# A change to a kernel

A Trainium2 kernel in raw Bass. Each change is traced through the code before it is run; then its result is given, and at the end why.

## The inputs

From the reference program:

~~~python
D_MODEL = 1024
BATCH = 1
SEQ = 128
DEPTH = 2
DEC_BATCH = 1
DEC_SEQ = 512
PAST_LEN = 128
GRID_W = 64
HGRN_HEADS = 8
HGRN_DK = 128
HGRN_DV = 128
HGRN_WIDTH = HGRN_HEADS * HGRN_DK
HGRN_CHUNK = 64
ATTN_HEADS = 16
KV_HEADS = 4
HEAD_DIM = 64
ATTN_WIDTH = ATTN_HEADS * HEAD_DIM
KV_WIDTH = KV_HEADS * HEAD_DIM
Q_BLOCK = 128
ATTN_SCALE = HEAD_DIM ** -0.5
ROPE_THETA = 10000.0
PEER_HEADS = 8
PEER_KEY_DIM = 256
PEER_HALF = PEER_KEY_DIM // 2
N_KEYS = 128
N_EXPERTS = N_KEYS * N_KEYS
PEER_TOPK = 16
PEER_BLOCK = 128
DEEPNORM_ALPHA = (2 * DEPTH) ** 0.25
DEEPNORM_BETA = (8 * DEPTH) ** -0.25
EPS = 1e-6
IN_SIZES = (HGRN_WIDTH, HGRN_WIDTH, HGRN_WIDTH, HGRN_WIDTH, HGRN_WIDTH, ATTN_WIDTH, KV_WIDTH, KV_WIDTH, D_MODEL, D_MODEL)
IN_COLS = sum(IN_SIZES)
IN_OFFSETS = tuple(np.cumsum(IN_SIZES)[:-1].tolist())
kernel_name = 'hybrid_hgrn2_gqa_peer_diffusion_step'
_drawn_inputs = setup_inputs
def setup_inputs(seed: int = 0) -> dict:
    key = jax.random.key(seed)
    ks = jax.random.split(key, 26)
    def nrm(k, shape, s):
        return jax.random.normal(k, shape, jnp.float32) * s
    D = D_MODEL
    return {
        'x_prompt': nrm(ks[0], (BATCH, SEQ, D), 1.0),
        'x_sample': nrm(ks[1], (DEC_BATCH, DEC_SEQ, D), 1.0),
        'cache_attn_k': nrm(ks[2], (DEC_BATCH, DEPTH, PAST_LEN, KV_HEADS, HEAD_DIM), 1.0),
        'cache_attn_v': nrm(ks[3], (DEC_BATCH, DEPTH, PAST_LEN, KV_HEADS, HEAD_DIM), 1.0),
        'state_hgrn': nrm(ks[4], (DEC_BATCH, DEPTH, 2, HGRN_HEADS, HGRN_DK, HGRN_DV), 0.5),
        'c': nrm(ks[5], (DEC_BATCH, D), 1.0),
        'c_ctx': nrm(ks[6], (D,), 1.0),
        'w_mod': nrm(ks[7], (DEPTH, D, 6 * D), 0.5 * D ** -0.5),
        'b_mod': nrm(ks[8], (DEPTH, 6 * D), 0.02),
        'w_in': nrm(ks[9], (DEPTH, D, IN_COLS), D ** -0.5),
        'hgrn_lb_logits': nrm(ks[10], (2, DEPTH, HGRN_WIDTH), 0.1),
        'hgrn_norm_g': 1.0 + nrm(ks[11], (DEPTH, HGRN_DV), 0.02),
        'q_norm_g': 1.0 + nrm(ks[12], (DEPTH, HEAD_DIM), 0.02),
        'k_norm_g': 1.0 + nrm(ks[13], (DEPTH, HEAD_DIM), 0.02),
        'w_branch_rec': nrm(ks[14], (DEPTH, HGRN_WIDTH, D), HGRN_WIDTH ** -0.5),
        'w_branch_att': nrm(ks[15], (DEPTH, ATTN_WIDTH, D), ATTN_WIDTH ** -0.5),
        'w_out': nrm(ks[16], (DEPTH, D, D), DEEPNORM_BETA * D ** -0.5),
        'ln1_g': 1.0 + nrm(ks[17], (DEPTH, D), 0.02),
        'ln1_b': nrm(ks[18], (DEPTH, D), 0.02),
        'ln2_g': 1.0 + nrm(ks[19], (DEPTH, D), 0.02),
        'ln2_b': nrm(ks[20], (DEPTH, D), 0.02),
        'peer_w_query': nrm(ks[21], (DEPTH, D, PEER_HEADS * PEER_KEY_DIM), D ** -0.5),
        'peer_sub_keys': nrm(ks[22], (DEPTH, PEER_HEADS, 2, N_KEYS, PEER_HALF), PEER_HALF ** -0.5),
        'peer_u': nrm(ks[23], (DEPTH, N_EXPERTS, D), D ** -0.5),
        'peer_v': nrm(ks[24], (DEPTH, N_EXPERTS, D), DEEPNORM_BETA),
    }
def setup_inputs(seed=0):
    import zlib
    import numpy as np
    out = dict(_drawn_inputs(seed))
    spreads = {}
    factors = {'cache_attn_k': 8.0,
     'cache_attn_v': 8.0,
     'state_hgrn': 8.0,
     'hgrn_norm_g': 8.0,
     'q_norm_g': 8.0,
     'k_norm_g': 7.553}
    for name, (base, spread) in spreads.items():
        noise = np.random.default_rng([zlib.crc32(name.encode()), seed]).standard_normal(out[name].shape)
        drawn = base * np.exp(spread * noise) if base else spread * noise
        out[name] = __import__('jax').numpy.asarray(drawn.astype(out[name].dtype))
    for name, factor in factors.items():
        out[name] = (out[name] * factor).astype(out[name].dtype)
    return out
~~~

## The kernel

This version passes the check below. Parts that the changes do not touch are left out, as marked.

~~~python
from contextlib import ExitStack
import numpy as np
import concourse.bass as bass
from concourse import mybir
F32 = mybir.dt.float32
U32 = mybir.dt.uint32
U8 = mybir.dt.uint8
ALU = mybir.AluOpType
ACT = mybir.ActivationFunctionType
AX = mybir.AxisListType
P = 128
DEPTH = 2
D = 1024
KD = D // P
NT = 5
T = NT * P
LAT = T - P
HALF = T // 2
HEADS = 8
KV = 4
HD = 64
QH = 16
# ... lines 23 to 29 left out
CB = 512
ALPHA = float((2 * DEPTH) ** 0.25)
EPS = 1e-6
SCALE = HD ** -0.5
# ... lines 34 to 36 left out
ROWS = 8
# ... lines 38 to 46 left out
def build(nc, ins, outs):
    with ExitStack() as ctx:
        def sb(name, shape, dt=F32):
            return ctx.enter_context(nc.sbuf_tensor(name, shape, dt))
        def sem(name):
            return ctx.enter_context(nc.semaphore(name))
        x = sb("x", [P, NT, D])
        ring = sb("ring", [P, 2, KD, CB])
        ident = sb("ident", [P, P])
        cos = sb("cos", [P, NT - 1, 32])
        sin = sb("sin", [P, NT - 1, 32])
# ... lines 58 to 60 left out
        bmod = sb("bmod", [P, DEPTH, 48])
        modv = sb("modv", [P, 48, 2])
        cond = sb("cond", [P, KD, 2])
        rows_g = sb("rows_g", [P, DEPTH, P + 2 * HD])
# ... lines 65 to 67 left out
        small = sb("small", [P, 256])
        layer_base = sb("layer_base", [P, 1])
        hT = sb("hT", [P, KD, T])
        late = sb("late", [P, 8192])
        arena = sb("arena", [P, 23552])
        banks = ctx.enter_context(nc.psum_tensor("banks", [P, 8, 512], F32))
        def pair(b, n=T):
            return banks[:, b:b + 2, :].rearrange("p a n -> p (a n)")[:, 0:n]
        def halves(b):
            return banks[:, b:b + 2, 0:HALF]
        class Region:
            def __init__(self, base, at=0):
                self.base, self.at = base, at
            def take(self, n):
                self.at += n
                assert self.at <= self.base.shape[1], (self.at, self.base.shape)
# ... lines 84 to 89 stand in the diff
        hq, hv, hk0, hk1, ksum, sc = (reg.take(T) for _ in range(6))
        hk = [hk0, hk1]
        sig = [reg.take(T) for _ in range(2)]
        gl = [r3(reg.take(NT * 129), 129) for _ in range(2)]
        pre = [r3(reg.take(NT * 129), 129) for _ in range(2)]
        E = [reg.take(T) for _ in range(2)]
        X = [reg.take(T) for _ in range(2)]
        qdec = [reg.take(T) for _ in range(2)]
# ... lines 98 to 121 stand in the diff
        sgB = [reg.take(HALF) for _ in range(2)]
        y1 = reg.take(HALF)
        y2 = reg.take(HALF)
# ... lines 125 to 134 left out
        reg = Region(late, 6144)
# ... lines 136 to 150 left out
        w_free = [sem(f"w_free{s}") for s in range(2)]
        bank_free = [sem(f"bank_free{b}") for b in range(8)]
        to_act = [sem(f"to_act{b}") for b in range(8)]
# ... lines 154 to 159 stand in the diff
        v_ready, ksum_ready, tot_ready = sem("v_ready"), sem("ksum_ready"), sem("tot_ready")
        dif_ready = [sem(f"dif_ready{b}") for b in range(2)]
        exp_ready = [sem(f"exp_ready{b}") for b in range(2)]
        e_free = [sem(f"e_free{b}") for b in range(2)]
        x_ready = [sem(f"x_ready{b}") for b in range(2)]
        kdt_ready, sc_ready, state_ready = sem("kdt_ready"), sem("sc_ready"), sem("state_ready")
        hnew_ready, hnew_sent = sem("hnew_ready"), sem("hnew_sent")
# ... lines 167 to 180 stand in the diff
        var_ready, std_ready = sem("var_ready"), sem("std_ready")
# ... lines 182 to 187 left out
        row_free = [sem(f"row_free{j}") for j in range(ROWS)]
        dots_ready, gelu_ready, wv_ready = sem("dots_ready"), sem("gelu_ready"), sem("wv_ready")
        acc_zero, acc_seen, acc_done = sem("acc_zero"), sem("acc_seen"), sem("acc_done")
        acc_free = sem("acc_free")
# ... lines 192 to 208 left out
        def _(sp):
            with sp.Fori(0, DEPTH * NB // 2) as i:
                for s in range(2):
                    sp.wait_ge(w_free[s], 1)
                    sp.sem_inc(w_free[s], -1)
# ... lines 214 to 219 left out
                         ).then_inc(stored, 16)
# ... lines 221 to 228 stand in the diff
            nc.gpsimd.memset(layer_base[:], 0.0)
            pool.wait_ge(init, INIT)
            with pool.Fori(0, DEPTH) as l:
# ... lines 232 to 237 left out
                with pool.Fori(0, HEADS) as h:
                    pool.wait_ge(pre_ready, 2)
                    pool.sem_inc(pre_ready, -2)
                    for n, (d, s) in enumerate(units):
# ... lines 242 to 244 left out
                        pool.wait_ge(e_free[n % 2], 1)
                        pool.sem_inc(e_free[n % 2], -1)
# ... lines 247 to 250 left out
                    for n, (d, to_end) in enumerate([(0, 0), (0, 1), (1, 1), (1, 0)]):
                        base = pre[d][:, :, 1 - d:129 - d]
                        ref = pre[d][:, :, 128 * to_end:128 * to_end + 1].to_broadcast([P, NT, P])
                        pool.wait_ge(e_free[n % 2], 1)
                        pool.sem_inc(e_free[n % 2], -1)
                        nc.gpsimd.tensor_tensor(r3(E[n % 2], P), base, ref, ALU.subtract
                                                ).then_inc(dif_ready[n % 2], 1)
# ... lines 258 to 269 stand in the diff
                pool.wait_ge(sk_arrived, 1)
                pool.sem_inc(sk_arrived, -1)
                nc.gpsimd.tensor_copy(skT, ring[:, B_SK % 2].rearrange("p k (a n) -> p (k a) n", n=NKEYS)[:, 0:16])
                pool.drain().then_inc(sk_ready, 1)
                pool.drain().then_inc(w_free[B_SK % 2], 1)
                phase_barrier(pool, "pool")
                with pool.Fori(0, NT) as t:
                    pool.wait_ge(idx_ready, 1)
                    pool.sem_inc(idx_ready, -1)
                    for table in ("peer_u", "peer_v"):
                        with pool.Fori(0, SLOTS // ROWS) as i:
                            for r in range(0, ROWS, STAGED):
                                for j in range(r, r + STAGED):
                                    pool.wait_ge(row_free[j], 1)
                                    pool.sem_inc(row_free[j], -1)
# ... lines 285 to 298 left out
        def _(act):
# ... lines 300 to 314 left out
            def square_root(n):
                act.wait_ge(var_ready, 1)
                act.sem_inc(var_ready, -1)
                nc.scalar.activation(small[:, 0:n], small[:, 0:n], ACT.Sqrt).then_inc(std_ready, 1)
            with act.Fori(0, DEPTH) as l:
                phase_barrier(act, "act")
                for k in range(KD):
# ... lines 322 to 324 left out
                    nc.scalar.activation(hT[:, k, 0:P], banks[:, b, 0:P], ACT.Identity,
                                         bias=modv[:, SH1 * 8 + k, 0:1], scale=modv[:, SC1 * 8 + k, 0:1]
# ... lines 327 to 337 left out
                with act.Fori(0, HEADS) as h:
# ... lines 339 to 345 left out
                    for d in range(2):
# ... lines 347 to 349 left out
                        nc.scalar.activation(hk[d].rearrange("p (a n) -> p a n", a=2), halves(b), ACT.Sigmoid,
                                             scale=-1.0).then_inc(kneg_ready, 1)
# ... lines 352 to 357 left out
                    for d in range(2):
                        c = bass.ds((l * 2 + d) * HEADS + h, 1)
                        nc.scalar.activation(gl[d][:, :, 1:129], r3(sig[d], P), ACT.Ln,
                                             bias=lbf[:, c], scale=omlb[:, c]).then_inc(log_ready, 1)
# ... lines 362 to 383 left out
                    for d in range(2):
                        act.dma_start(outs[4][bass.ds((l * 2 + d) * HEADS + h, 1)].rearrange("a p n -> p (a n)"),
                                      hnew[:, d, :]).then_inc(hnew_sent, 16)
                    act.wait_ge(to_act[4], 1)
                    act.sem_inc(to_act[4], -1)
                    nc.scalar.activation(osq, pair(4), ACT.Square).then_inc(osq_ready, 1)
# ... lines 390 to 395 left out
                act.dma_start(kpast, ins["cache_k"][bass.ds(l, 1)].rearrange("a p n -> p (a n)")).then_inc(past_full, 16)
                act.dma_start(vpast, ins["cache_v"][bass.ds(l, 1)].rearrange("a p n -> p (a n)")).then_inc(past_full, 16)
                for g in range(3 * NT):
                    b = g % 8
                    c = (1024, 0, 512)[g // NT]
# ... lines 401 to 410 stand in the diff
                for kp in range(2):
                    act.wait_ge(to_act[2 * kp], 1)
# ... lines 413 to 457 stand in the diff
                with act.Fori(0, KD):
                    for f in range(2):
                        act.wait_ge(sg_free[f], 1)
                        act.sem_inc(sg_free[f], -1)
# ... lines 462 to 501 left out
                def peer_act(t, more):
# ... lines 503 to 512 left out
                    for first, count, mine in ((0, TURNS_A, ALL_ROWS), (TURNS_A, TURNS - TURNS_A, PE_ROWS)):
                        with act.Fori(0, count) as i:
                            for n, j in enumerate(mine):
                                act.wait_ge(diag_used, 1)
                                act.sem_inc(diag_used, -1)
                                nc.scalar.activation(diag[n % DIAGS], ident[:], ACT.Copy,
                                                     scale=wv[:, bass.ds((i + first) * ROWS + j, 1)]
# ... lines 520 to 531 left out
        def _(pe):
# ... lines 533 to 547 left out
            def at(b, t):
                return banks[:, b + t // 4, t % 4 * P:(t % 4 + 1) * P]
# ... lines 550 to 558 left out
            with pe.Fori(0, DEPTH) as l:
                with pe.Fori(0, B_GATE // 2):
                    for s in range(2):
                        pe.wait_ge(w_full[s], 16)
# ... lines 563 to 574 stand in the diff
                    pe.wait_ge(bank_free[4 + b], 1)
                    pe.sem_inc(bank_free[4 + b], -1)
                    nc.tensor.transpose(banks[:, 4 + b, 0:P], x[:, 0, k * P:(k + 1) * P], ident[:]
# ... lines 578 to 582 left out
                    last.then_inc(to_dve[b], 1)
# ... lines 584 to 665 left out
                for g in range(3 * NT):
# ... lines 667 to 671 left out
                    if g % NT == NT - 1:
# ... lines 673 to 680 stand in the diff
                    for t in range(NT + 1):
                        src = qkv[:, t, 1024 + kp * P:1024 + (kp + 1) * P] if t < NT else kpast[:, kp * P:(kp + 1) * P]
                        last = nc.tensor.transpose(at(2 * kp, t), src, ident[:])
# ... lines 684 to 746 stand in the diff
                        s = (B_MIX + n) % 2
                        pe.wait_ge(w_full[s], 16)
                        pe.sem_inc(w_full[s], -16)
                        for f in range(2):
                            for c, rhs in enumerate([hT, hT, orecT, oattT]):
# ... lines 752 to 758 left out
                                last.then_inc((to_act if c < 2 else to_dve)[b], 1)
                        pe.drain().then_inc(w_free[s], 1)
# ... lines 761 to 817 left out
                with pe.Fori(0, NT) as t:
# ... lines 819 to 843 left out
                    pe.drain().then_inc(acc_free, 1)
# ... lines 845 to 847 left out
        def _(dve):
# ... lines 849 to 851 left out
            m = r3(small[:, 0:16], 8)
            V.tensor_tensor(m, z[0], z[1], ALU.max)
# ... lines 854 to 859 stand in the diff
            V.tensor_copy(masks[:].rearrange("p n i -> p (n i)"), arena[:, 0:(2 * NL + 1) * P])
# ... lines 861 to 868 left out
            V.tensor_scalar(lbf[:, 16:32], lbf[:, 16:32], LOG_FLOOR, None, ALU.add).then_inc(lb_ready, 1)
            dve.drain()
            def inverse_root(n):
                dve.drain().then_inc(var_ready, 1)
                dve.wait_ge(std_ready, 1)
                dve.sem_inc(std_ready, -1)
                V.reciprocal(small[:, 0:n], small[:, 0:n])
                dve.drain()
# ... lines 877 to 913 left out
            with dve.Fori(0, DEPTH) as l:
                with dve.Fori(0, B_GATE // 2) as i:
# ... lines 916 to 925 stand in the diff
                                    1.0, None, ALU.add)
                phase_barrier(dve, "dve")
                for k in range(KD):
                    b = k % 4
                    dve.wait_ge(to_dve[b], 1)
                    dve.sem_inc(to_dve[b], -1)
                    V.tensor_scalar(hT[:, k, P:T], banks[:, b, :], modv[:, SC1 * 8 + k, 1:2],
                                    modv[:, SH1 * 8 + k, 1:2], ALU.mult, ALU.add).then_inc(bank_free[b], 1)
                phase_barrier(dve, "dve")
                phase_barrier(dve, "dve")
                with dve.Fori(0, HEADS) as h:
# ... lines 937 to 1001 left out
                    V.tensor_tensor(r3(o1, P), r3(pair(4), P), small[:, 0:NT].unsqueeze(2).to_broadcast([P, NT, P]),
                                    ALU.mult).then_inc(bank_free[4], 1)
                    dve.drain()
                    V.tensor_tensor(r3(o1, P), r3(o1, P), rows_g[:, bass.ds(l, 1), 0:P].to_broadcast([P, NT, P]),
                                    ALU.mult)
                    dve.drain()
# ... lines 1008 to 1067 stand in the diff
                        dve.wait_ge(sg_ready[f], 1)
                        dve.sem_inc(sg_ready[f], -1)
                        dve.wait_ge(to_dve[4 * f + 2], 1)
                        dve.sem_inc(to_dve[4 * f + 2], -1)
                        V.tensor_tensor(y1, banks[:, 4 * f + 2, 0:HALF], sgA[f], ALU.mult
                                        ).then_inc(bank_free[4 * f + 2], 1)
                        dve.wait_ge(to_dve[4 * f + 3], 1)
                        dve.sem_inc(to_dve[4 * f + 3], -1)
                        V.tensor_tensor(y2, banks[:, 4 * f + 3, 0:HALF], sgB[f], ALU.mult
                                        ).then_inc(bank_free[4 * f + 3], 1)
                        dve.drain().then_inc(sg_free[f], 1)
# ... lines 1079 to 1145 left out
                def peer_dve(t, more):
                    ht = h2[:, bass.ds(t, 1), :].rearrange("p a n -> p (a n)")
                    with dve.Fori(0, TURNS) as i:
                        for j in range(ROWS):
                            dve.wait_ge(row_full[j], (((l * NT + t) * 2) * TURNS + i + 1) * 16)
                            V.scalar_tensor_tensor(grow[j], grow[j], 1.0, ht, ALU.mult, ALU.mult,
                                                   accum_out=av[:, bass.ds(i * ROWS + j, 1)]
# ... lines 1153 to 1206 left out
def rotary_tables():
# ... lines 1208 to 1210 left out
    return [np.ascontiguousarray(f(ang).astype(np.float32).reshape(NT - 1, P, 32).transpose(1, 0, 2))
            for f in (np.cos, np.sin)]
def layout(inputs):
    a = {k: np.asarray(v) for k, v in inputs.items()}
# ... lines 1215 to 1221 stand in the diff
    def block(w):
        return w.reshape(KD, P, CB).transpose(1, 0, 2).reshape(P, KD * CB)
# ... lines 1224 to 1238 left out
    cos, sin = rotary_tables()
# ... lines 1240 to 1273 left out
~~~

## The check

Each version is built for the chip and then run in the instruction-level simulator with its race detector on. The run must end, and the outputs must be finite and agree with the reference within bounds. A version can fail by a data race, a semaphore race, a deadlock, NaN or inf, wrong values, a read of memory that it has not written, or a refusal by the build. The simulator fills memory that was never written with NaN and refuses most reads of bytes that still belong to an earlier tile. The race detector takes semaphore waits and drains, with what follows from them, as order. Queue order serves between TensorE's matmuls and transposes, except in the row-tile case below; on another engine it does not order a compute instruction's write after an earlier compute instruction's read, whatever the distance. It also counts as data races, when nothing orders them, two engines on one PSUM bank and 32-partition quadrant, reads included; two matmuls from different row tiles of one tiling mode into one bank and quadrant; and two Pool instructions in which different Q7 cores both read or both write the same 16 partitions, the cores being counted from each operand's start partition. A wait on an engine's compute instruction covers its earlier compute instructions. Most reads of SBUF or PSUM bytes last written under another tensor's name are refused, padding included.

## Change 1, to the kernel above

~~~diff
--- before.py
+++ after.py
@@ -84,6 +84,7 @@
                 return self.base[:, self.at - n:self.at]
         def r3(ap, b):
             return ap.rearrange("p (a b) -> p a b", b=b)
+        modrows = arena[0:2, 0:6 * D]
         sgate = r3(arena[:, 0:5120], D)
         orecT = r3(arena[:, 5120:10240], T)
         reg = Region(arena, 10240)
@@ -98,24 +99,26 @@
         reg2 = Region(late)
         kdT = [reg2.take(T) for _ in range(2)]
         S = [r3(reg2.take(4 * P), P) for _ in range(2)]
-        hnew = r3(reg2.take(2 * P), P)
         o1 = reg2.take(T)
         osq = reg2.take(T)
         tot = r3(reg2.take(2 * NT), NT)
+        hnew = r3(late[:, 7936:8192], P)
         oattT = r3(arena[:, 0:5120], T)
         reg = Region(arena, 10240)
         qkv = r3(reg.take(NT * 1536), 1536)
         KT = r3(reg.take(2 * 768), 768)
         kpast = reg.take(256)
         vpast = reg.take(256)
-        qstage = r3(reg.take(T), P)
-        qTs = reg.take(T)
+        qTs = [reg.take(T) for _ in range(2)]
         pr = [reg.take(T) for _ in range(2)]
-        PTc = [reg.take(P) for _ in range(2)]
         reg2 = Region(late)
-        PT = [r3(reg2.take(NT * LAT), LAT) for _ in range(2)]
-        nt1 = reg2.take(1280)
-        nt2 = reg2.take(1280)
+        PT = [r3(reg2.take(T), P) for _ in range(2)]
+        onorm = reg2.take(T)
+        qstage = [r3(reg2.take(T), P) for _ in range(2)]
+        nt1 = reg2.take(NT * CB)
+        nt2 = arena[:, 0:NT * CB]
+        low = [small[:, 128 + 10 * b:138 + 10 * b] for b in range(2)]
+        psum = [small[:, 148 + 10 * b:158 + 10 * b] for b in range(2)]
         yT = r3(arena[:, 10240:15360], T)
         reg = Region(arena, 15360)
         sgA = [reg.take(HALF) for _ in range(2)]
@@ -154,6 +157,7 @@
         to_dve = [sem(f"to_dve{b}") for b in range(8)]
         left = {e: sem(f"left_{e}") for e in ("pe", "act", "dve")}
         enter = {e: sem(f"enter_{e}") for e in ("pe", "act", "dve")}
+        modrows_ready = sem("modrows_ready")
         heads_set = sem("heads_set")
         s0_full = sem("s0_full")
         kneg_ready, log_ready, pre_ready = sem("kneg_ready"), sem("log_ready"), sem("pre_ready")
@@ -167,14 +171,14 @@
         osq_ready, ms_ready, rms_ready = sem("osq_ready"), sem("ms_ready"), sem("rms_ready")
         o1_ready = sem("o1_ready")
         qkv_ready, past_full = sem("qkv_ready"), sem("past_full")
-        qkn_pool, qkn_pe, qkn_act = sem("qkn_pool"), sem("qkn_pe"), sem("qkn_act")
+        qkn_pool, kn_pe, kn_act = sem("qkn_pool"), sem("kn_pe"), sem("kn_act")
         kvnew_sent, kt_ready = sem("kvnew_sent"), sem("kt_ready")
-        qst_ready, qst_free, qts_ready = sem("qst_ready"), sem("qst_free"), sem("qts_ready")
-        max_ready = [sem(f"max_ready{b}") for b in range(2)]
-        prob_raw = [sem(f"prob_raw{b}") for b in range(2)]
+        qst_ready = [sem(f"qst_ready{b}") for b in range(2)]
+        qst_free = [sem(f"qst_free{b}") for b in range(2)]
+        low_ready = [sem(f"low_ready{b}") for b in range(2)]
         prob_ready = [sem(f"prob_ready{b}") for b in range(2)]
         pt_ready = [sem(f"pt_ready{b}") for b in range(2)]
-        pt_free = [sem(f"pt_free{b}") for b in range(2)]
+        onorm_ready = sem("onorm_ready")
         sg_ready = [sem(f"sg_ready{b}") for b in range(2)]
         sg_free = [sem(f"sg_free{b}") for b in range(2)]
         bc_ready, ln_full = sem("bc_ready"), sem("ln_full")
@@ -221,8 +225,8 @@
             sp.wait_ge(stored, 32)
         @block.gpsimd
         def _(pool):
-            for s in w_free + e_free + pt_free + sg_free + row_free + bank_free \
-                    + [qst_free, acc_free]:
+            for s in w_free + e_free + qst_free + sg_free + row_free + bank_free \
+                    + [acc_free]:
                 pool.sem_inc(s, 1)
             pool.sem_inc(hnew_sent, 32)
             pool.sem_inc(diag_used, DIAGS - 1)
@@ -258,12 +262,12 @@
                 phase_barrier(pool, "pool")
                 pool.wait_ge(qkn_pool, 1)
                 pool.sem_inc(qkn_pool, -1)
-                for kp in range(2):
-                    with pool.Fori(0, 4) as i:
-                        pool.wait_ge(qst_free, 1)
-                        pool.sem_inc(qst_free, -1)
-                        nc.gpsimd.tensor_copy(qstage, qkv[:, :, bass.ds((kp * 4 + i) * P, P)]
-                                              ).then_inc(qst_ready, 1)
+                with pool.Fori(0, QH // 4) as i:
+                    for b in range(2):
+                        pool.wait_ge(qst_free[b], 1)
+                        pool.sem_inc(qst_free[b], -1)
+                        nc.gpsimd.tensor_copy(qstage[b], qkv[:, :, bass.ds((2 * i + b) * P, P)]
+                                              ).then_inc(qst_ready[b], 1)
                 phase_barrier(pool, "pool")
                 phase_barrier(pool, "pool")
                 phase_barrier(pool, "pool")
@@ -401,10 +405,15 @@
                     act.wait_ge(to_act[b], 1)
                     act.sem_inc(to_act[b], -1)
                     nc.scalar.copy(qkv[:, g % NT, c:c + CB], banks[:, b, :]).then_inc(bank_free[b], 1)
-                act.drain().then_inc(qkv_ready, 1)
-                square_root(NT * 20)
-                act.wait_ge(qkn_act, 1)
-                act.sem_inc(qkn_act, -1)
+                    if g % NT == NT - 1:
+                        act.drain().then_inc(qkv_ready, 1)
+                    if g == NT + 1:
+                        square_root(NT * KV)
+                    if g == 2 * NT + 1:
+                        square_root(NT * 8)
+                square_root(NT * 8)
+                act.wait_ge(kn_act, 1)
+                act.sem_inc(kn_act, -1)
                 for n in range(2):
                     act.dma_start(outs[2 + n][bass.ds(l, 1)].rearrange("a p n -> p (a n)"),
                                   qkv[:, 0, 1024 + 256 * n:1280 + 256 * n]).then_inc(kvnew_sent, 16)
@@ -413,45 +422,48 @@
                     act.sem_inc(to_act[2 * kp], -1)
                     nc.scalar.copy(KT[:, kp, :], pair(2 * kp, 768)).then_inc(bank_free[2 * kp], 1)
                     act.drain().then_inc(kt_ready, 1)
-                for kp in range(2):
-                    with act.Fori(0, 4) as i:
-                        act.wait_ge(to_act[6], 1)
-                        act.sem_inc(to_act[6], -1)
-                        nc.scalar.copy(qTs, pair(6)).then_inc(bank_free[6], 1)
-                        act.drain().then_inc(qts_ready, 1)
-                        def probs(u):
-                            n = P if u % NT == 0 else T
-                            act.wait_ge(max_ready[u % 2], 1)
-                            act.sem_inc(max_ready[u % 2], -1)
-                            nc.scalar.activation(pr[u % 2][:, 0:n], pair(2 * (u % 2), n), ACT.Exp,
-                                                 bias=small[:, 128 + u % 2:129 + u % 2], scale=SCALE,
-                                                 accum_out=small[:, 130 + u % 2:131 + u % 2]
-                                                 ).then_inc(prob_raw[u % 2], 1)
-                            act.drain().then_inc(bank_free[2 * (u % 2)], 1)
-                        def evacuate(u):
-                            half, qt = divmod(u, NT)
+                def queries(b):
+                    act.wait_ge(to_act[4], 1)
+                    act.sem_inc(to_act[4], -1)
+                    nc.scalar.copy(qTs[b], pair(4)).then_inc(bank_free[4], 1)
+                    act.sem_inc(qst_free[b], 1)
+                def exponentials(b, u):
+                    n = P if u % NT == 0 else T
+                    act.wait_ge(low_ready[u % 2], 1)
+                    act.sem_inc(low_ready[u % 2], -1)
+                    nc.scalar.activation(pr[u % 2][:, 0:n], pair(2 * (u % 2), n), ACT.Exp,
+                                         bias=low[b][:, u:u + 1], scale=-1.0, accum_out=psum[b][:, u:u + 1]
+                                         ).then_inc(prob_ready[u % 2], 1)
+                def deliver(p):
+                    act.wait_ge(to_act[4], 1)
+                    act.sem_inc(to_act[4], -1)
+                    nc.scalar.copy(oattT[:, bass.ds(p, 1), :].rearrange("p a n -> p (a n)"), pair(4)
+                                   ).then_inc(bank_free[4], 1)
+                def att_pair(b, before, more):
+                    for u in range(2 * NT):
+                        if u % 2 == 0:
                             act.wait_ge(to_act[4], 1)
                             act.sem_inc(to_act[4], -1)
-                            if qt == 0:
-                                act.wait_ge(pt_free[half], 1)
-                                act.sem_inc(pt_free[half], -1)
-                                nc.scalar.copy(PTc[half], banks[:, 4, 0:P]).then_inc(bank_free[4], 1)
-                            else:
-                                nc.scalar.copy(PT[half][:, :, (qt - 1) * P:qt * P], r3(pair(4), P)
-                                               ).then_inc(bank_free[4], 1)
-                            if qt == NT - 1:
-                                act.drain().then_inc(pt_ready[half], 1)
-                        for u in range(2 * NT):
-                            probs(u)
-                            if u:
-                                evacuate(u - 1)
-                        evacuate(2 * NT - 1)
-                        act.wait_ge(to_act[6], 1)
-                        act.sem_inc(to_act[6], -1)
-                        nc.scalar.copy(oattT[:, bass.ds(kp * 4 + i, 1), 0:P].rearrange("p a n -> p (a n)"),
-                                       banks[:, 7, 0:P])
-                        nc.scalar.copy(oattT[:, bass.ds(kp * 4 + i, 1), P:T].rearrange("p a n -> p (a n)"),
-                                       banks[:, 6, :]).then_inc(bank_free[6], 1)
+                            n = 1 if u % NT == 0 else NT
+                            nc.scalar.copy(PT[0][:, 0:n, :], r3(pair(4, n * P), P)).then_inc(bank_free[4], 1)
+                            act.drain().then_inc(pt_ready[0], 1)
+                        if u + 2 < 2 * NT:
+                            exponentials(b, u + 2)
+                        elif more:
+                            exponentials(1 - b, u + 2 - 2 * NT)
+                        if u == 1 and before is not None:
+                            deliver(before)
+                        if u == 5 and more:
+                            queries(1 - b)
+                queries(0)
+                for u in range(2):
+                    exponentials(0, u)
+                att_pair(0, None, True)
+                with act.Fori(0, QH // 4 - 1) as i:
+                    att_pair(1, 2 * i, True)
+                    att_pair(0, 2 * i + 1, True)
+                att_pair(1, QH // 2 - 2, False)
+                deliver(QH // 2 - 1)
                 act.wait_ge(kvnew_sent, 32)
                 act.sem_inc(kvnew_sent, -32)
                 phase_barrier(act, "act")
@@ -563,12 +575,19 @@
                         pe.sem_inc(w_full[s], -16)
                         pe.wait_ge(bank_free[s], 1)
                         pe.sem_inc(bank_free[s], -1)
-                        for c in range(4):
-                            for k in range(KD):
-                                last = nc.tensor.matmul(banks[:, s, 2 * c:2 * c + 2], ring[:, s, k, c * P:(c + 1) * P],
-                                                        cond[:, k, :], start=k == 0, stop=k == KD - 1)
+                        for k in range(KD):
+                            last = nc.tensor.matmul(banks[0:2, s, :], cond[:, k, :], ring[:, s, k, :],
+                                                    start=k == 0, stop=k == KD - 1)
                         last.then_inc(to_dve[s], 1)
                         pe.drain().then_inc(w_free[s], 1)
+                pe.wait_ge(modrows_ready, 1)
+                pe.sem_inc(modrows_ready, -1)
+                pe.wait_ge(bank_free[2], 1)
+                pe.sem_inc(bank_free[2], -1)
+                for m in range(48):
+                    last = nc.tensor.transpose(banks[:, 2, 2 * m:2 * m + 2], modrows[:, m * P:(m + 1) * P],
+                                               ident[0:2, 0:2])
+                last.then_inc(to_dve[2], 1)
                 phase_barrier(pe, "pe")
                 for k in range(KD):
                     b = k % 4
@@ -673,8 +692,12 @@
                         pe.drain().then_inc(w_free[s], 1)
                 pe.wait_ge(past_full, 32)
                 pe.sem_inc(past_full, -32)
-                pe.wait_ge(qkn_pe, 1)
-                pe.sem_inc(qkn_pe, -1)
+                pe.wait_ge(kn_pe, 1)
+                pe.sem_inc(kn_pe, -1)
+                for b in (1, 3):
+                    pe.wait_ge(bank_free[b], 1)
+                    pe.sem_inc(bank_free[b], -1)
+                    pe.sem_inc(bank_free[b], 1)
                 for kp in range(2):
                     pe.wait_ge(bank_free[2 * kp], 1)
                     pe.sem_inc(bank_free[2 * kp], -1)
@@ -684,63 +707,89 @@
                     last.then_inc(to_act[2 * kp], 1)
                 pe.wait_ge(kt_ready, 2)
                 pe.sem_inc(kt_ready, -2)
-                for kp in range(2):
-                    with pe.Fori(0, 4):
-                        pe.wait_ge(qst_ready, 1)
-                        pe.sem_inc(qst_ready, -1)
-                        pe.wait_ge(bank_free[6], 1)
-                        pe.sem_inc(bank_free[6], -1)
-                        for t in range(NT):
-                            last = nc.tensor.transpose(at(6, t), qstage[:, t, :], ident[:])
-                        last.then_inc(to_act[6], 1)
-                        pe.drain().then_inc(qst_free, 1)
-                        pe.wait_ge(qts_ready, 1)
-                        pe.sem_inc(qts_ready, -1)
-                        def score(u):
-                            half, qt = divmod(u, NT)
-                            rows = slice(64 * half, 64 * half + 64)
-                            b = 2 * (u % 2)
-                            pe.wait_ge(bank_free[b], 1)
-                            pe.sem_inc(bank_free[b], -1)
-                            lhs = qTs[rows, qt * P:(qt + 1) * P]
-                            if qt == 0:
-                                last = nc.tensor.matmul(banks[:, b, 0:P], lhs, KT[rows, kp, 0:P], start=True, stop=True)
-                            else:
-                                nc.tensor.matmul(banks[:, b, :], lhs, KT[rows, kp, P:T], start=True, stop=True)
-                                last = nc.tensor.matmul(banks[:, b + 1, 0:P], lhs, KT[rows, kp, T:T + P],
-                                                        start=True, stop=True)
-                            last.then_inc(to_dve[b], 1)
-                        def turn(u):
-                            pe.wait_ge(prob_ready[u % 2], 1)
-                            pe.sem_inc(prob_ready[u % 2], -1)
-                            pe.wait_ge(bank_free[4], 1)
-                            pe.sem_inc(bank_free[4], -1)
-                            for j in range(1 if u % NT == 0 else NT):
-                                last = nc.tensor.transpose(at(4, j), pr[u % 2][:, j * P:(j + 1) * P], ident[:])
-                            last.then_inc(to_act[4], 1)
-                        def weigh(half):
-                            rows = slice(64 * half, 64 * half + 64)
-                            c = 1280 + (2 * kp + half) * HD
-                            pe.wait_ge(pt_ready[half], 1)
-                            pe.sem_inc(pt_ready[half], -1)
-                            if half == 0:
-                                pe.wait_ge(bank_free[6], 1)
-                                pe.sem_inc(bank_free[6], -1)
-                            nc.tensor.matmul(banks[rows, 7, 0:P], qkv[:, 0, c:c + HD], PTc[half], start=True, stop=True)
-                            for j in range(NT):
-                                lhs = qkv[:, j + 1, c:c + HD] if j < NT - 1 else vpast[:, c - 1280:c - 1280 + HD]
-                                last = nc.tensor.matmul(banks[rows, 6, :], lhs, PT[half][:, j, :],
-                                                        start=j == 0, stop=j == NT - 1)
-                            last.then_inc(pt_free[half], 1)
-                        score(0)
-                        for u in range(2 * NT):
-                            if u + 1 < 2 * NT:
-                                score(u + 1)
-                            turn(u)
-                            if u == NT + 1:
-                                weigh(0)
-                        weigh(1)
-                        pe.drain().then_inc(to_act[6], 1)
+                def queries(b):
+                    pe.wait_ge(qst_ready[b], 1)
+                    pe.sem_inc(qst_ready[b], -1)
+                    pe.wait_ge(bank_free[4], 1)
+                    pe.sem_inc(bank_free[4], -1)
+                    for t in range(NT):
+                        last = nc.tensor.transpose(at(4, t), qstage[b][:, t, :], ident[:])
+                    last.then_inc(to_act[4], 1)
+                def score(b, u):
+                    half, qt = divmod(u, NT)
+                    rows = slice(64 * half, 64 * half + 64)
+                    c = 2 * (u % 2)
+                    lhs = qTs[b][rows, qt * P:(qt + 1) * P]
+                    if qt == 0:
+                        last = nc.tensor.matmul(banks[:, c, 0:P], lhs, KT[rows, b, 0:P], start=True, stop=True)
+                    else:
+                        nc.tensor.matmul(banks[:, c, :], lhs, KT[rows, b, P:T], start=True, stop=True)
+                        last = nc.tensor.matmul(banks[:, c + 1, 0:P], lhs, KT[rows, b, T:T + P], start=True, stop=True)
+                    last.then_inc(to_dve[c], 1)
+                def turn(u):
+                    pe.wait_ge(prob_ready[u % 2], 1)
+                    pe.sem_inc(prob_ready[u % 2], -1)
+                    pe.wait_ge(bank_free[4], 1)
+                    pe.sem_inc(bank_free[4], -1)
+                    for j in range(1 if u % NT == 0 else NT):
+                        last = nc.tensor.transpose(at(4, j), pr[u % 2][:, j * P:(j + 1) * P], ident[:])
+                    last.then_inc((to_act, to_dve)[u % 2][4], 1)
+                def weigh(b, u):
+                    half, qt = divmod(u, NT)
+                    pe.wait_ge(pt_ready[u % 2], 1)
+                    pe.sem_inc(pt_ready[u % 2], -1)
+                    out = at(6, qt)[:, half * HD:(half + 1) * HD]
+                    c = 1280 + (2 * b + half) * HD
+                    if qt == 0:
+                        last = nc.tensor.matmul(out, PT[u % 2][:, 0, :], qkv[:, 0, c:c + HD], start=True, stop=True)
+                    for j in range(NT if qt else 0):
+                        v = qkv[:, j + 1, c:c + HD] if j < NT - 1 else vpast[:, c - 1280:c - 1280 + HD]
+                        last = nc.tensor.matmul(out, PT[u % 2][:, j, :], v, start=j == 0, stop=j == NT - 1)
+                    if u == 2 * NT - 1:
+                        last.then_inc(to_dve[6], 1)
+                def output():
+                    pe.wait_ge(bank_free[4], 1)
+                    pe.sem_inc(bank_free[4], -1)
+                    for t in range(NT):
+                        last = nc.tensor.transpose(at(4, t), onorm[:, t * P:(t + 1) * P], ident[:])
+                    last.then_inc(to_act[4], 1)
+                def att_pair(b, before, more):
+                    for u in range(2 * NT):
+                        turn(u)
+                        if u + 2 < 2 * NT:
+                            score(b, u + 2)
+                        elif more:
+                            score(1 - b, u + 2 - 2 * NT)
+                        if u == 1 and before:
+                            pe.wait_ge(onorm_ready, 1)
+                            pe.sem_inc(onorm_ready, -1)
+                            output()
+                        if u == 5 and more:
+                            queries(1 - b)
+                        if u:
+                            weigh(b, u - 1)
+                        elif before:
+                            weigh(1 - b, 2 * NT - 1)
+                for b in (0, 2, 6):
+                    pe.wait_ge(bank_free[b], 1)
+                    pe.sem_inc(bank_free[b], -1)
+                queries(0)
+                pe.wait_ge(bank_free[4], 1)
+                pe.sem_inc(bank_free[4], -1)
+                pe.sem_inc(bank_free[4], 1)
+                for u in range(2):
+                    score(0, u)
+                att_pair(0, False, True)
+                with pe.Fori(0, QH // 4 - 1):
+                    att_pair(1, True, True)
+                    att_pair(0, True, True)
+                att_pair(1, True, False)
+                weigh(1, 2 * NT - 1)
+                pe.wait_ge(onorm_ready, 1)
+                pe.sem_inc(onorm_ready, -1)
+                output()
+                for b in (0, 2, 6):
+                    pe.sem_inc(bank_free[b], 1)
                 phase_barrier(pe, "pe")
                 with pe.Fori(0, KD // 2):
                     for n in range(2):
@@ -854,6 +903,7 @@
             dve.drain()
             for j in range(DEPTH):
                 V.tensor_tensor(z[j], z[j], m, ALU.subtract).then_inc(lb_shifted, j)                    if j else V.tensor_tensor(z[j], z[j], m, ALU.subtract)
+            V.tensor_scalar(rows_g[:, :, P:P + HD], rows_g[:, :, P:P + HD], -SCALE, None, ALU.mult)
             dve.wait_ge(lb_exped, 1)
             V.tensor_tensor(m, z[0], z[1], ALU.add)
             V.memset(lbf[:, 0:16], LOG_FLOOR)
@@ -916,10 +966,14 @@
                     for s in range(2):
                         dve.wait_ge(to_dve[s], 1)
                         dve.sem_inc(to_dve[s], -1)
-                        V.tensor_tensor(
-                            modv[:, bass.ds((2 * i + s) * 4, 4), :], r3(banks[:, s, 0:8], 2),
-                            bmod[:].rearrange("p l m -> p (l m)")[:, bass.ds(l * 48 + (2 * i + s) * 4, 4)]
-                            .unsqueeze(2).to_broadcast([P, 4, 2]), ALU.add).then_inc(bank_free[s], 1)
+                        V.tensor_copy(modrows[:, bass.ds((2 * i + s) * CB, CB)], banks[0:2, s, :]
+                                      ).then_inc(bank_free[s], 1)
+                dve.drain().then_inc(modrows_ready, 1)
+                dve.wait_ge(to_dve[2], 1)
+                dve.sem_inc(to_dve[2], -1)
+                V.tensor_tensor(modv[:], r3(banks[:, 2, 0:96], 2),
+                                bmod[:, bass.ds(l, 1), :].rearrange("p a m -> p (a m)").unsqueeze(2)
+                                .to_broadcast([P, 48, 2]), ALU.add).then_inc(bank_free[2], 1)
                 dve.drain()
                 for part in (SC1, SC2):
                     V.tensor_scalar(modv[:, part * 8:part * 8 + 8, :], modv[:, part * 8:part * 8 + 8, :],
@@ -1008,60 +1062,75 @@
                     V.tensor_tensor(r3(o1, P), r3(o1, P), sgate[:, :, bass.ds(h * P, P)], ALU.mult
                                     ).then_inc(o1_ready, 1)
                 phase_barrier(dve, "dve")
-                dve.wait_ge(qkv_ready, 1)
-                dve.sem_inc(qkv_ready, -1)
-                for t in range(NT):
-                    V.tensor_tensor(nt1, qkv[:, t, 0:1280], qkv[:, t, 0:1280], ALU.mult)
-                    dve.drain()
-                    V.tensor_reduce(small[:, 20 * t:20 * t + 20], r3(nt1, HD), AX.X, ALU.add)
-                    dve.drain()
-                V.tensor_scalar(small[:, 0:100], small[:, 0:100], 1.0 / HD, EPS, ALU.mult, ALU.add)
-                inverse_root(100)
-                for t in range(NT):
-                    v = r3(qkv[:, t, 0:1280], HD)
-                    V.tensor_tensor(v, v, small[:, 20 * t:20 * t + 20].unsqueeze(2).to_broadcast([P, 20, HD]), ALU.mult)
-                    dve.drain()
-                    V.tensor_tensor(v[:, 0:QH], v[:, 0:QH],
-                                    rows_g[:, bass.ds(l, 1), P:P + HD].to_broadcast([P, QH, HD]), ALU.mult)
-                    V.tensor_tensor(v[:, QH:20], v[:, QH:20],
-                                    rows_g[:, bass.ds(l, 1), P + HD:P + 2 * HD].to_broadcast([P, KV, HD]), ALU.mult)
-                    dve.drain()
-                    if t:
-                        c, s = (y[:, t - 1:t, :].to_broadcast([P, 20, 32]) for y in (cos, sin))
-                        a, b = r3(nt1, HD), r3(nt2, HD)
-                        V.tensor_tensor(a[:, :, 0:32], v[:, :, 0:32], c, ALU.mult)
-                        V.tensor_tensor(a[:, :, 32:64], v[:, :, 0:32], s, ALU.mult)
-                        V.tensor_tensor(b[:, :, 0:32], v[:, :, 32:64], s, ALU.mult)
-                        V.tensor_tensor(b[:, :, 32:64], v[:, :, 32:64], c, ALU.mult)
-                        dve.drain()
-                        V.tensor_tensor(v[:, :, 0:32], a[:, :, 0:32], b[:, :, 0:32], ALU.subtract)
-                        V.tensor_tensor(v[:, :, 32:64], a[:, :, 32:64], b[:, :, 32:64], ALU.add)
-                for s in (qkn_pool, qkn_pe, qkn_act):
-                    dve.drain().then_inc(s, 1)
-                for kp in range(2):
-                    with dve.Fori(0, 4):
-                        def highest(u):
-                            b = 2 * (u % 2)
-                            dve.wait_ge(to_dve[b], 1)
-                            dve.sem_inc(to_dve[b], -1)
-                            c = small[:, 128 + u % 2:129 + u % 2]
-                            V.reduce_max(c, pair(b, P if u % NT == 0 else T), AX.X)
-                            dve.drain()
-                            V.tensor_scalar(c, c, -SCALE, None, ALU.mult).then_inc(max_ready[u % 2], 1)
-                        def normalise(u):
-                            n = P if u % NT == 0 else T
-                            dve.wait_ge(prob_raw[u % 2], 1)
-                            dve.sem_inc(prob_raw[u % 2], -1)
-                            c = small[:, 130 + u % 2:131 + u % 2]
-                            V.reciprocal(c, c)
-                            dve.drain()
-                            V.tensor_scalar(pr[u % 2][:, 0:n], pr[u % 2][:, 0:n], c, None, ALU.mult
-                                            ).then_inc(prob_ready[u % 2], 1)
-                        for u in range(2 * NT):
-                            highest(u)
-                            if u:
-                                normalise(u - 1)
-                        normalise(2 * NT - 1)
+                for c, heads, gain in ((1024, KV, P + HD), (0, 8, P), (512, 8, P)):
+                    n = heads * HD
+                    dve.wait_ge(qkv_ready, 1)
+                    dve.sem_inc(qkv_ready, -1)
+                    v = qkv[:, :, c:c + n].rearrange("p t (h d) -> p t h d", d=HD)
+                    a, b = (y[:, 0:NT * n].rearrange("p (t h d) -> p t h d", t=NT, d=HD) for y in (nt1, nt2))
+                    V.tensor_tensor(a, v, v, ALU.mult)
+                    dve.drain()
+                    V.tensor_reduce(small[:, 0:NT * heads], r3(nt1[:, 0:NT * n], HD), AX.X, ALU.add)
+                    dve.drain()
+                    V.tensor_scalar(small[:, 0:NT * heads], small[:, 0:NT * heads], 1.0 / HD, EPS, ALU.mult, ALU.add)
+                    inverse_root(NT * heads)
+                    V.tensor_tensor(v, v, r3(small[:, 0:NT * heads], heads).unsqueeze(3)
+                                    .to_broadcast([P, NT, heads, HD]), ALU.mult)
+                    dve.drain()
+                    V.tensor_tensor(v, v, rows_g[:, bass.ds(l, 1), gain:gain + HD].unsqueeze(2)
+                                    .to_broadcast([P, NT, heads, HD]), ALU.mult)
+                    dve.drain()
+                    lat = v[:, 1:NT]
+                    cs, sn = (y[:].unsqueeze(2).to_broadcast([P, NT - 1, heads, 32]) for y in (cos, sin))
+                    V.tensor_tensor(a[:, 1:NT, :, 0:32], lat[:, :, :, 0:32], cs, ALU.mult)
+                    V.tensor_tensor(a[:, 1:NT, :, 32:64], lat[:, :, :, 0:32], sn, ALU.mult)
+                    V.tensor_tensor(b[:, 1:NT, :, 0:32], lat[:, :, :, 32:64], sn, ALU.mult)
+                    V.tensor_tensor(b[:, 1:NT, :, 32:64], lat[:, :, :, 32:64], cs, ALU.mult)
+                    dve.drain()
+                    V.tensor_tensor(lat[:, :, :, 0:32], a[:, 1:NT, :, 0:32], b[:, 1:NT, :, 0:32], ALU.subtract)
+                    V.tensor_tensor(lat[:, :, :, 32:64], a[:, 1:NT, :, 32:64], b[:, 1:NT, :, 32:64], ALU.add)
+                    dve.drain()
+                    if c == 1024:
+                        dve.drain().then_inc(kn_pe, 1)
+                        dve.drain().then_inc(kn_act, 1)
+                dve.drain().then_inc(qkn_pool, 1)
+                def lowest(b, u):
+                    c = 2 * (u % 2)
+                    dve.wait_ge(to_dve[c], 1)
+                    dve.sem_inc(to_dve[c], -1)
+                    V.tensor_reduce(low[b][:, u:u + 1], pair(c, P if u % NT == 0 else T), AX.X, ALU.min
+                                    ).then_inc(low_ready[u % 2], 1)
+                def normalise(b):
+                    dve.wait_ge(to_dve[6], 1)
+                    dve.sem_inc(to_dve[6], -1)
+                    V.reciprocal(psum[b], psum[b])
+                    dve.drain()
+                    V.tensor_tensor(onorm.rearrange("p (t h d) -> p t h d", t=NT, d=HD),
+                                    pair(6).rearrange("p (t h d) -> p t h d", t=NT, d=HD),
+                                    psum[b].rearrange("p (h t) -> p t h", h=2).unsqueeze(3)
+                                    .to_broadcast([P, NT, 2, HD]), ALU.mult).then_inc(onorm_ready, 1)
+                def att_pair(b, before, more):
+                    for u in range(2 * NT):
+                        if u % 2:
+                            dve.wait_ge(to_dve[4], 1)
+                            dve.sem_inc(to_dve[4], -1)
+                            n = 1 if u % NT == 0 else NT
+                            V.tensor_copy(PT[1][:, 0:n, :], r3(pair(4, n * P), P)).then_inc(bank_free[4], 1)
+                            dve.drain().then_inc(pt_ready[1], 1)
+                        if u + 2 < 2 * NT:
+                            lowest(b, u + 2)
+                        elif more:
+                            lowest(1 - b, u + 2 - 2 * NT)
+                        if u == 0 and before:
+                            normalise(1 - b)
+                for u in range(2):
+                    lowest(0, u)
+                att_pair(0, False, True)
+                with dve.Fori(0, QH // 4 - 1):
+                    att_pair(1, True, True)
+                    att_pair(0, True, True)
+                att_pair(1, True, False)
+                normalise(1)
                 phase_barrier(dve, "dve")
                 with dve.Fori(0, KD) as n:
                     for f in range(2):
@@ -1215,7 +1284,7 @@
     w_in = a["w_in"]
     off = np.cumsum([0, 1024, 1024, 1024, 1024, 1024, 1024, 256, 256, 1024, 1024])
     hq, hff, hfb, hi, hg, aq, ak, av, ga, gb = (w_in[:, :, off[n]:off[n + 1]] for n in range(10))
-    order = [h for kp in range(2) for i in range(4) for h in (8 * kp + i, 8 * kp + 4 + i)]
+    order = [h for i in range(4) for kp in range(2) for h in (8 * kp + i, 8 * kp + 4 + i)]
     aq = aq.reshape(DEPTH, D, QH, HD)[:, :, order].reshape(DEPTH, D, D)
     watt = a["w_branch_att"].reshape(DEPTH, QH, HD, D)[:, order].reshape(DEPTH, D, D)
     sk = a["peer_sub_keys"].transpose(0, 4, 1, 2, 3).reshape(DEPTH, P, 2048)
~~~

### Trace

1. Hunks in order.
- `modrows` aliases `arena[0:2, 0:6144]`, over `sgate` and part of `orecT`.
- `hnew` moves to `late[:, 7936:8192]`. `qTs`, `qstage`, `PT`, `low` and `psum` become pairs. `onorm` and `nt1` sit in `late`; `nt2` is `arena[:, 0:2560]`.
- Semaphores: `modrows_ready`, `kn_*`, `qst_*[b]`, `low_ready` and `onorm_ready` are new; `qts_ready`, `prob_raw` and `pt_free` go.
- Pool: seeds `qst_free[b]` with 1 and stages pair `2*i+b` into `qstage[b]`.
- ACT: three `qkv_ready` signals, three roots, a pipelined attention in which `queries` ends with a bare `act.sem_inc(qst_free[b], 1)`.
- PE: modulation into `banks[0:2, s, :]`, 48 transposes into bank 2; new `queries`, `score`, `turn`, `weigh`, `output`.
- DVE: query gain times `-SCALE`, `modrows` copies, grouped norm and rotary, `lowest`, `normalise`.
- Layout: the head order interleaves `kp`.

2. Space and legality. `late` holds 2·640 + 640 + 2·640 + 2560 = 5760 elements, below `hnew` at 7936. `low` and `psum` end at `small[:, 168]`, and the roots use at most columns 0 to 40. `banks[0:2, s, :]` is one bank, with operands at partition 0. Each modulation transpose writes two fp32 columns from a 2×128 input with `ident[0:2, 0:2]`. Every DVE instruction has at most one PSUM input, the widest pattern is four-dimensional, and Pool touches only SBUF. No refusal follows from these lines.

3. Modulation. DVE writes `modrows`, drains onto `modrows_ready`; PE waits, takes `bank_free[2]`, and DVE returns it after the add. Columns `2m:2m+2` give `modv[:, m, :]`, provided `B_GATE` is 12; that constant is left out. Can the scaled `rows_g` be read early? It is followed by a `dve.drain()` after `lb_ready`, long before its use.

4. Norm handshake. ACT signals `qkv_ready` at g = 4, 9, 14 and takes roots after g = 6, g = 11 and the loop, for 20, 40 and 40 columns. DVE raises `var_ready` after the first `qkv_ready`, which needs only g ≤ 4. Banks for g ≥ 8 are freed by ACT copies at g − 8. No cycle forms, and each count is three against three.

5. Bank 4 in attention. PE order in a middle pair: turn0, turn1, output, turn2 … turn5, queries, turn6 … turn9. ACT receives `to_act[4]` as evac0, deliver, evac2, evac4, queries, evac6, evac8, which is its own program order; odd turns go to `to_dve[4]`. Each taker waits for the single `bank_free[4]` token. The order matches on all three engines.

6. `score` lost its `bank_free` wait. Does `score(b, u+2)` overwrite a bank still being read? `turn(u)` precedes it and waits `prob_ready[u % 2]`, attached to the exponential of u, which itself waited `low_ready` from `lowest(u)`. Both readers are done. At u = 4 and 5 the row tile changes while the bank parity keeps score 4 in banks 0, 1 and score 5 in bank 2; score 6 reuses bank 0 after `prob_ready` of u = 4. Closed by that wait.

7. `qTs[1-b]` lost `qts_ready`. Its first reader is `score(1-b, 0)` at u = 8; `turn(6)` already took `bank_free[4]`, attached to the `qTs` copy. The prologue has the same wait spelled out before `score(0, u)`. The rewrite follows `to_act[4]`, which covers earlier PE scores.

8. `pr` and `PT`. Exponential u+2 rewrites `pr[u % 2]` after `low_ready`, which follows `score(u+2)`, issued on PE after `turn(u)`; a wait on the later matmul covers the transposes. Evacuation u rewrites `PT[u % 2]` after `turn(u)`, issued after `weigh(u-2)`. Covered likewise.

9. Banks 6, 7. In the next pair `weigh(1-b, 9)` runs at u = 0 and raises `to_dve[6]`; at u = 1 PE waits `onorm_ready` before `weigh(b, 0)`. DVE reaches `normalise` after `lowest(b, 2)`, which needs only `score(b, 2)`. No cycle. The groups in bank 6 run one after another, each opening with `start`; the Trainium skill, "PSUM — Partial Sum Buffer", states that this clears bits and not data, so finished groups survive. `psum[b]` is rewritten by `exponentials(1-b, 0)` at u = 8, after DVE's `low_ready` chain, later than `normalise`.

10. Values. Scores are s' = −SCALE·q·k; `low` is min s', and exp(−s' + low) equals exp(SCALE·(q·k − max)). Pair p = 2i + b uses `KT[rows, b]` and value head `2*b + half`, matching the new `order`. `deliver` indices run 0 to 7 in pair order. The arithmetic agrees.

11. `qstage[b]` reuse. The removed line was `pe.drain().then_inc(qst_free, 1)`. Now ACT does `act.wait_ge(to_act[4], 1)`, the copy, then `act.sem_inc(qst_free[b], 1)`. Is Pool's rewrite ordered after PE's transposes of `qstage[b]`? The increment is not attached to the copy, so it says nothing of the copy's completion; the PSUM page warns of exactly that for sequencer instructions. But Pool needs only the transposes finished, and the ACT wait on `to_act[4]` precedes the increment in program order. If the wait blocks the sequencer, the chain PE transpose → `to_act[4]` → ACT wait → `qst_free[b]` → Pool holds. The passing code's `wait_ge` followed by `sem_inc(..., -1)` needs the same blocking for its counts to hold. Counts: four takes and four returns per b per layer, ending at 1.

12. Semaphore ordering on `qst_free[b]`. Seed 1, Pool takes, copies, `qst_ready[b]`, PE, `to_act[4]`, ACT increments. Each increment follows the previous decrement through that chain, so one increment meets each wait.

13. `prob_ready`, `low_ready`, `pt_ready`, `to_dve[c]`: can a second increment come before the first is taken? Exponential u+2 depends on `score(u+2)`, after PE's decrement in `turn(u)`. `score(u+2)` follows exponential u, after DVE's decrement in `lowest(u)`. `pt_ready` of u+2 follows `turn(u+2)`, after `weigh(u)`. All stay at 0 or 1.

14. KT transposes span banks 0, 1 and 2, 3. Banks 1 and 3 were last read by ACT at g = 9 and 11; the new `for b in (1, 3)` waits cover them. Bank 5 (g = 13) is written by `queries(0)` after `bank_free[4]` (g = 12) and `qst_ready`, which follows `qkn_pool` and the third `qkv_ready` drain. Bank 7 (g = 7) precedes those drains too. The PE take of banks 0, 2 follows the KT copies.

15. `nt2` shares bytes with `oattT`; the first `deliver` follows `qkn_pool`. On DVE, group n+1 writes `a` after the drain closing group n. `hnew` now lies outside the attention tiles, but inside the `late` region from 6144 used elsewhere; those allocations and the wait on `hnew_sent` are left out.

16. Weighing. No printed line gives an unordered access, an unmatched count or a wrong index. The riskiest new access is Pool's rewrite of `qstage[b]`, closed by `act.wait_ge(to_act[4], 1)` ahead of the bare increment; next is the unseen overlap at `hnew`. The forecast is a pass, with a data race as the likeliest alternative.

Verdict before the run: it passes the check (chance of passing: 66 in 100).

### Result

The version passed the check.

## Why change 1 passed

A near version failed with a data race:

~~~text
RaceCondition: Single-core race (core 0)
WRITE(late) without proper synchronization with prior op READ(late) that updates hnew_sent to 16, but this WRITE only waited on hnew_sent >= 0 since its last clear or decrement (256 increments before that are not counted). The prior op is SDMA packets on HWDGE queue of Activation (qActDynamicHW) engines 0,1,2,3,4,5,6,7,8,9,10,11,12,13,14,15 (#44 on engine 0).
[cut]
~~~

From that version to this one:

~~~diff
--- before.py
+++ after.py
@@ -100,8 +100,8 @@
         kdT = [reg2.take(T) for _ in range(2)]
         S = [r3(reg2.take(4 * P), P) for _ in range(2)]
-        hnew = r3(reg2.take(2 * P), P)
         o1 = reg2.take(T)
         osq = reg2.take(T)
         tot = r3(reg2.take(2 * NT), NT)
+        hnew = r3(late[:, 7936:8192], P)
         oattT = r3(arena[:, 0:5120], T)
         reg = Region(arena, 10240)
~~~

The weak place is `hnew`, which an ACT-queue DMA may still be reading when the head loop ends. The rule, from the message, is that a write over a DMA's source must be ordered after that DMA.

In the near version `hnew` follows `kdT` (1280) and `S` (1024), at `late[:, 2304:2560]`. The new layout puts `qstage[0]` at 1920:2560, after `PT` (1280) and `onorm` (640). The racing write is likely Pool's `tensor_copy(qstage[b], ...)`, which waits only on the phase barrier, `qkn_pool` and `qst_free[b]`. The message's 256 equals the seed 32 plus 7 × 32, likely the last head of layer 0.

`hnew = r3(late[:, 7936:8192], P)` lies above the attention tiles, which end at 5760.

In the original kernel those bytes belonged to `PT[0]`, written by ACT only after `pe.wait_ge(past_full, 32)`. That wait likely protected them (not run). The Trainium skill, "DMA: Bandwidth & Descriptors", says that on one queue of one SDMA engine a completed descriptor implies that earlier ones have finished reading. The `kpast` and `vpast` loads follow the `hnew` stores on the ACT queue. Pool's first copy does not pass through that wait.

On a chip. No chip run of this version is shown, and a pass in the simulator leaves that open.

The trace in hindsight. Step 15 decided it: `hnew` "lies outside the attention tiles", backed by the 5760 of step 2. The trace never computed the old offset 2304:2560, so it missed the overlap with `qstage[0]` that the move avoids. Step 16 ranked the `qst_free[b]` reuse above it.

Step 1 is false in counting `PT` among the tiles that "become pairs": `PT` was a pair already and only shrinks. Step 9 is false in "`psum[b]` is rewritten by `exponentials(1-b, 0)`". That call writes `psum[1-b]`, the tile `normalise(1 - b)` reads, and the ordering argument still holds.

Step 3 rested on the left-out `B_GATE`, step 15 on the left-out tiles from 6144, and step 11 on the assumption that a wait blocks the sequencer. The pass settles these three for the simulator only.

To carry over. When a change re-lays tiles in a region shared across phases, add up the offsets of every earlier tile that an outgoing DMA reads. Then check that the first new writer of those bytes waits on something ordered after that DMA.
